# A change to a kernel

A Trainium2 kernel in raw Bass. Each change is traced through the code before it is run; then its result is given, and at the end why.

## The inputs

From the reference program:

~~~python
D_MODEL = 1024
BATCH = 1
SEQ = 256
DEPTH = 2
DEC_BATCH = 8
DEC_SEQ = 8
PAST_LEN = 2048
PAGE_SIZE = 128
MIX_WIDTH = D_MODEL
A_WIDTH = MIX_WIDTH // 2
B_WIDTH = MIX_WIDTH - A_WIDTH
CHUNK_A = 128
A_HEADS = 4
A_HEAD_DIM = A_WIDTH // A_HEADS
B_EXPAND = 128
B_HEADS = B_WIDTH // B_EXPAND
B_DK = B_EXPAND
B_DV = B_WIDTH // B_HEADS
B_QK = B_HEADS * B_DK
CHUNK_B = 64
IN_COLS = 2 * A_WIDTH + 2 * B_QK + 2 * B_WIDTH
SPLITS = [A_WIDTH, 2 * A_WIDTH, 2 * A_WIDTH + B_QK, 2 * A_WIDTH + 2 * B_QK, 2 * A_WIDTH + 2 * B_QK + B_WIDTH]
D_FF = 2816
N_EXPERTS = 8
TOP_K = 2
N_DENSE = (DEPTH + 1) // 2
N_MOE = DEPTH // 2
ALPHA = (2.0 * DEPTH) ** 0.25
BETA = (8.0 * DEPTH) ** -0.25
LN_EPS = 1e-5
RMS_EPS = 1e-6
kernel_name = "hymba_gmlp_hgrn2_deepnorm_adaln_moe_step"
_drawn_inputs = setup_inputs
def setup_inputs(seed: int = 0) -> dict:
    key = jax.random.key(seed)
    ks = jax.random.split(key, 32)
    def nrm(k, shape, scale):
        return jax.random.normal(k, shape, jnp.float32) * scale
    d = D_MODEL
    gate_offset = jnp.concatenate([jnp.zeros((2 * d,), jnp.float32), jnp.ones((d,), jnp.float32),
                                   jnp.zeros((2 * d,), jnp.float32), jnp.ones((d,), jnp.float32)])
    return {
        'x_prompt': nrm(ks[0], (BATCH, SEQ, d), 1.0),
        'x_sample': nrm(ks[1], (DEC_BATCH, DEC_SEQ, d), 1.0),
        'state_hgrn': nrm(ks[2], (DEPTH, DEC_BATCH, B_HEADS, B_DK, B_DV), 0.5),
        'c_prompt': nrm(ks[3], (BATCH, d), 1.0),
        'c_sample': nrm(ks[4], (DEC_BATCH, d), 1.0),
        'w_ada': nrm(ks[5], (DEPTH, d, 6 * d), 0.2 * d ** -0.5),
        'b_ada': nrm(ks[6], (DEPTH, 6 * d), 0.02) + gate_offset,
        'w_in': nrm(ks[7], (DEPTH, d, IN_COLS), d ** -0.5),
        'w_out': nrm(ks[8], (DEPTH, MIX_WIDTH, d), BETA * MIX_WIDTH ** -0.5),
        'a_ln_w': 1.0 + nrm(ks[9], (DEPTH, A_WIDTH), 0.02),
        'a_ln_b': nrm(ks[10], (DEPTH, A_WIDTH), 0.02),
        'a_ws': nrm(ks[11], (DEPTH, A_HEADS, CHUNK_A, CHUNK_A), CHUNK_A ** -0.5),
        'a_bs': 1.0 + nrm(ks[12], (DEPTH, A_HEADS, CHUNK_A), 0.02),
        'lb_logits': nrm(ks[13], (DEPTH, B_QK), 0.5),
        'b_norm_w': 1.0 + nrm(ks[14], (DEPTH, B_DV), 0.02),
        'ln1_w': 1.0 + nrm(ks[15], (DEPTH, d), 0.02),
        'ln1_b': nrm(ks[16], (DEPTH, d), 0.02),
        'ln2_w': 1.0 + nrm(ks[17], (DEPTH, d), 0.02),
        'ln2_b': nrm(ks[18], (DEPTH, d), 0.02),
        'w_ff_gate': nrm(ks[19], (N_DENSE, d, D_FF), d ** -0.5),
        'w_ff_up': nrm(ks[20], (N_DENSE, d, D_FF), d ** -0.5),
        'w_ff_down': nrm(ks[21], (N_DENSE, D_FF, d), BETA * D_FF ** -0.5),
        'w_router': nrm(ks[22], (N_MOE, d, N_EXPERTS), d ** -0.5),
        'e_gate': nrm(ks[23], (N_MOE, N_EXPERTS, d, D_FF), d ** -0.5),
        'e_up': nrm(ks[24], (N_MOE, N_EXPERTS, d, D_FF), d ** -0.5),
        'e_down': nrm(ks[25], (N_MOE, N_EXPERTS, D_FF, d), BETA * D_FF ** -0.5),
    }
def setup_inputs(seed=0):
    import zlib
    import numpy as np
    out = dict(_drawn_inputs(seed))
    spreads = {}
    factors = {'a_ln_w': 8.018, 'a_ln_b': 8.204, 'a_bs': 4.836, 'b_norm_w': 6.038}
    for name, (base, spread) in spreads.items():
        noise = np.random.default_rng([zlib.crc32(name.encode()), seed]).standard_normal(out[name].shape)
        drawn = base * np.exp(spread * noise) if base else spread * noise
        out[name] = __import__('jax').numpy.asarray(drawn.astype(out[name].dtype))
    for name, factor in factors.items():
        out[name] = (out[name] * factor).astype(out[name].dtype)
    return out
~~~

## The kernel

This version passes the check below. Parts that the changes do not touch are left out, as marked.

~~~python
from contextlib import ExitStack
import concourse.bass as bass
from concourse import mybir
ALU = mybir.AluOpType
ACT = mybir.ActivationFunctionType
AX = mybir.AxisListType
F32 = mybir.dt.float32
F32R = mybir.dt.float32r
I32 = mybir.dt.int32
P = 128
class Signal:
    def __init__(self, sem, per=1, base=0):
        self.sem, self.per, self.base = sem, per, base
    def at(self, turn, i=0):
        return turn * self.per + (self.base + i + 1)
def hybrid_trunk(nc, x_prompt, x_sample, state_hgrn, c_prompt, c_sample, w_ada, b_ada, w_in, w_out,
# ... lines 17 to 19 left out
    D = x_prompt.shape[2]
    TP = x_prompt.shape[1]
    NB, DS = x_sample.shape[0], x_sample.shape[1]
    TS = NB * DS
    T = TP + TS
    DEPTH = w_ada.shape[0]
    KD = D // P
    H = a_ws.shape[1]
    AW = H * P
    NE = w_router.shape[2]
# ... lines 30 to 32 left out
    NM = 6 * KD
    NC = 1 + NB
    TILES = [(0, P), (P, P), (TP, TS)]
    NT = len(TILES)
    VTILES = [(0, 0, P), (1, P, P), (2, TP, TS)]
# ... lines 38 to 40 left out
    CW = 256
# ... lines 42 to 47 left out
    WIN_ORDER = [6, 7, 4, 5, 8, 9, 2, 3, 0, 1, 10, 11]
    ADA_A = 2 * KD * P // CW
    NADA = 6 * D // CW
# ... lines 51 to 58 left out
    NEB = len(EB)
    parts = [w // CW for _, w in EB]
    MOE_ORDER = []
# ... lines 62 to 73 left out
    MOE_AT = {key: i for i, key in enumerate(MOE_ORDER)}
    NR = len(MOE_ORDER)
# ... lines 76 to 97 left out
    order = [("ada", i) for i in range(8)] + [("w", 0), ("w", 1), ("ada", 8)]
# ... lines 99 to 110 left out
    assert sorted(i for k, i in order if k == "ada") == list(range(NALL))
# ... lines 112 to 118 stand in the diff
            s = key[1] % 2 if key[0] == "w" else 2 + key[1] % 4
        else:
            if key == turned[0]:
# ... lines 122 to 130 left out
    with ExitStack() as ctx:
        def sb(name, shape, dt=F32, c=ctx):
            return c.enter_context(nc.sbuf_tensor(name, shape, dt))
        def signal(name, per=1, base=0):
            return Signal(ctx.enter_context(nc.semaphore(name)), per, base)
# ... lines 136 to 138 left out
        xT = sb("xT", [P, KD, T])
        ident = sb("ident", [P, P])
# ... lines 141 to 147 left out
        eps = sb("eps", [P, 3])
# ... lines 149 to 153 left out
        fold = sb("fold", [P, KD, NC])
        warm = sb("warm", [P, 1])
        modT = sb("modT", [P, NM, NC])
        wide = sb("wide", [P, 2 * CW])
# ... lines 158 to 163 stand in the diff
        act_hi = sb("act_hi", [P, KD, T], F32R, c=mixer)
# ... lines 165 to 167 left out
        with ExitStack() as c1:
# ... lines 169 to 176 left out
            S = sb("S", [P, H, T], c=c1)
# ... lines 178 to 198 left out
            ms, rs = vmv, vstat
# ... lines 200 to 205 stand in the diff
                lnx = sb("lnx", [P, 4, T], c=cx)
# ... lines 207 to 212 stand in the diff
            aa2 = sb("aa", [P, 2, 512], c=c2)
            sil, aa = (a[:].rearrange("p c n -> p (c n)")[:, 0:2 * T] for a in (sil2, aa2))
            lg = sb("lg", [P, 8, NT, NE], c=c2)
            cmp = sb("cmp", [P, 2, NT, NE, NE], c=c2)
            red = sb("red", [P, 8, NT], c=c2)
# ... lines 218 to 228 stand in the diff
                xg1 = [sb("xg1_hi", [P, KD, 2 * P], F32R, c=c4), sb("xg1_lo", [P, KD, 2 * P], F32R, c=c4)]
            dT_hi, dT_lo = ([a[:, 0:2 * T].rearrange("p (j t) -> p j t", t=T) for a in pair]
                            for pair in ((y_hi, tok_hi[:, 0, :]), (y_lo, tok_hi[:, 1, :])))
        with ExitStack() as c3:
            xtok = sb("xtok", [P, NT, D], c=c3)
            crow = sb("crow", [NC, D], c=c3)
            vrow = sb("vrow", [NV, DEPTH, P], c=c3)
# ... lines 236 to 246 stand in the diff
        crow_in = signal("crow_in")
# ... lines 248 to 331 left out
        x_ready = signal("x_ready", 2)
# ... lines 333 to 354 left out
        y_half = signal("y_half")
        NF = KD // 2
        gx_mm = signal("gx_mm", NE // 2 * NF)
        xg_hi_ready = signal("xg_hi_ready", NE // 2 * NF)
        xg_lo_ready = signal("xg_lo_ready", NE // 2 * NF)
        w_used = signal("w_used", NR)
        e_silu = signal("e_silu", NE * NEB)
        ea_ready = signal("ea_ready", NE * NEB)
# ... lines 363 to 375 stand in the diff
        out_T = signal("out_T", 2)
# ... lines 377 to 407 left out
        def expert_source(e, kind, b, i):
# ... lines 409 to 412 left out
            return tiled((e_gate if kind == "gate" else e_up)[0, e])[:, k0:k0 + nk, c0:c0 + w]
        def expert_slot(buf, s, kind, b):
            n = D if kind == "down" else EB[b][1]
# ... lines 416 to 421 stand in the diff
            return st[:].rearrange("p a b v -> p (a b v)") if s == RAW else kdsp[:]
        @block.sync
        def _(sp):
            def load(key, s, old):
# ... lines 426 to 429 left out
                what = ("ada",) + divmod(key[1], NADA) if key[0] == "ada" else split_keys[key[1]]
                sp.dma_start(slot_as(raw_slot(s), what[0]), chunk_source(*what)).then_inc(raw_in[s].sem, 16)
            sp.dma_start(crow[0:1, :], c_prompt).then_inc(crow_in.sem, 16)
            sp.dma_start(crow[1:NC, :], c_sample).then_inc(crow_in.sem, 16)
# ... lines 434 to 436 left out
            sp.dma_start(xtok[0:TS, 2, :], x_sample.rearrange("b s d -> (b s) d")).then_inc(x_in.sem, 16)
# ... lines 438 to 445 left out
            def expert_load(i, before_it):
                e, kind, b, part = MOE_ORDER[i]
# ... lines 448 to 462 left out
            for n, (half, t) in enumerate((half, t) for half in range(2) for t in range(NT)):
# ... lines 464 to 468 left out
                dst = y_prompt[0, t0:t0 + nt, cols] if t < 2 else y_sample.rearrange("b s d -> (b s) d")[:, cols]
                sp.dma_start(dst, xtok[0:nt, t, cols]).then_inc(outs.sem, 16)
            sp.wait_ge(outs.sem, 16 * 2 * NT)
        @block.gpsimd
        def _(pool):
            count = [0]
            def link(ins):
                count[0] += 1
                ins.then_inc(pool_link.sem, 1)
                pool.wait_ge(pool_link.sem, count[0])
            link(pool.memset(ident[:], 0.0))
            link(pool.affine_select(out=ident[:], in_=ident[:], compare_op=ALU.not_equal, fill=1.0, base=0,
                                    pattern=[[-1, P]], channel_multiplier=1))
# ... lines 482 to 485 left out
            for i, h in enumerate(LEVELS):
# ... lines 487 to 489 left out
                link(pool.affine_select(out=right, in_=one, compare_op=ALU.is_ge, fill=0.0, base=0,
                                        pattern=[[-2 * h, nb], [0, h]], channel_multiplier=1))
                link(pool.affine_select(out=right, in_=right, compare_op=ALU.is_ge, fill=0.0, base=h - 1,
                                        pattern=[[2 * h, nb], [0, h]], channel_multiplier=-1))
            link(pool.memset(keep[:], 1.0))
            link(pool.memset(keep[:, 0:TP].rearrange("p (a t) -> p a t", t=P)[:, :, 0:1], 0.0))
# ... lines 496 to 501 stand in the diff
                                    pattern=[[-DS, NB]], channel_multiplier=1))
            link(pool.affine_select(out=in_seq[:], in_=in_seq[:], compare_op=ALU.is_ge, fill=0.0, base=DS - 1,
                                    pattern=[[DS, NB]], channel_multiplier=-1))
            link(pool.tensor_tensor(in_half[:], in_seq[:, 0:NB // 2], in_seq[:, NB // 2:NB], ALU.add))
# ... lines 506 to 508 left out
            link(pool.affine_select(out=lower_e[:], in_=ones[:, 0:NE * NE].rearrange("p (i j) -> p i j", j=NE),
                                    compare_op=ALU.is_ge, fill=0.0, base=-1, pattern=[[1, NE], [-1, NE]],
                                    channel_multiplier=0))
            link(pool.memset(eps[:, 0:1], LN_EPS))
            link(pool.memset(eps[:, 2:3], 32.0 * 32.0 * LN_EPS))
            pool.memset(eps[:, 1:2], RMS_EPS).then_inc(consts.sem, 1)
            for l in range(DEPTH):
# ... lines 516 to 521 stand in the diff
                    pool.dma_start(states[h], state_hgrn[l, :, h].rearrange("b d v -> d b v")).then_inc(st_in[h].sem, 16)
# ... lines 523 to 527 left out
                pool.affine_select(out=wsT[:], in_=wsT[:], compare_op=ALU.is_ge, fill=0.0, base=0,
                                   pattern=[[0, H], [1, P]], channel_multiplier=-1).then_inc(ws_masked.sem, 1)
# ... lines 530 to 543 left out
                pool.dma_start(chunkv_sample[l].rearrange("b s a -> (b s) a"), vtok[0:TS, 2, :]).then_inc(cv_out.sem, 16)
# ... lines 545 to 549 left out
            pool.wait_ge(sp_out.sem, 16 * DEPTH)
            pool.wait_ge(cv_out.sem, 32 * DEPTH)
            for h in range(H):
                pool.wait_ge(st_out[h].sem, 16 * DEPTH)
            pool.affine_select(out=before[:], in_=ones[:], compare_op=ALU.is_ge, fill=0.0, base=-1,
                               pattern=[[1, P]], channel_multiplier=-1).then_inc(consts.sem, 1)
            pool.wait_ge(hs_ready.sem, hs_ready.at(DEPTH - 1, 7))
            pool.wait_ge(hp_ready.sem, hp_ready.at(DEPTH - 1, 7))
            for kk in range(KD):
                last = pool.tensor_scalar(xT[:, kk, :], xT[:, kk, :], lnA[:, DEPTH - 1, kk:kk + 1],
                                          lnA[:, DEPTH - 1, KD + kk:KD + kk + 1], ALU.mult, ALU.add)
# ... lines 561 to 566 stand in the diff
            pool.dma_start(ln_rows[:, 1, :], ln2_b[DEPTH - 1].partition_broadcast(P)).then_inc(fin_in.sem, 16)
# ... lines 568 to 578 left out
        def chunk_end(key):
            kind, l, c = key
# ... lines 581 to 595 left out
            return (6, 5 if ADA_A // 2 <= p < FREE_7 else 7)[p % 2]
# ... lines 597 to 604 stand in the diff
            n = VTILES[t][2]
# ... lines 606 to 608 left out
        def square_rows(i):
# ... lines 610 to 616 stand in the diff
            return (bank[1], bank[2]) if i else (bank[7], bank[6])
        @block.tensor
        def _(pe):
# ... lines 620 to 1041 left out
            def places():
                pe.wait_ge(sel_ready.sem, 1)
                pe.wait_ge(consts.sem, 3 + DEPTH)
# ... lines 1045 to 1059 left out
            def fill(rd, p, f):
                if p == 0:
# ... lines 1062 to 1068 stand in the diff
                else:
                    pe.wait_ge(xg_lo_ready.sem, xg_lo_ready.at(rd, NF * p + f - 1))
                b = bank[gather_bank(p, f)]
                for j in range(2):
                    kk = 2 * f + j
                    rows = [(tok_hi, 0), (tok_hi, 1), (tok_lo, 0), (tok_lo, 1), (tok_hi, 2)]
# ... lines 1075 to 1083 left out
            def gate_up(rd, e, kind, b, part):
# ... lines 1085 to 1091 left out
                if (kind, b) == ("gate", 0) and e % 2 == 0:
                    pe.wait_ge(xg_lo_ready.sem, xg_lo_ready.at(rd, NF * (e // 2) + NF // 2 * (part + 1) - 1))
# ... lines 1094 to 1100 left out
                last.then_inc(w_used.sem, 1)
            def turn(rd, e, b):
# ... lines 1103 to 1106 left out
                for j in range(EB[b][1] // P):
                    last = pe.transpose(bank[7][:, j * P:(j + 1) * P], aa2[:, b % 2, j * P:(j + 1) * P], ident[:])
                last.then_inc(eT_mm.sem, 1)
            def down(rd, e, b, part):
                wh, wl = slots(rd, e, "down", b, part)
# ... lines 1112 to 1118 stand in the diff
                        cols = slice(512 * half, 512 * half + 512)
                        last = split_mm(bank[5 + half][:, :], aT_hi[:, kt, :], aT_lo[:, kt, :], wh[:, j, cols], wl[:, j, cols],
                                        b == 0 and kt == 0, b == NEB - 1 and kt == EB[b][1] // P - 1, w_moves=True)
                last.then_inc(w_used.sem, 1)
            def last_down(rd):
# ... lines 1124 to 1126 left out
                for half in range(2):
                    cols = slice(512 * half, 512 * half + 512)
                    for j in range(2):
                        last = split_mm(bank[5 + half][:, :], aT_hi[:, j, :], aT_lo[:, j, :], wh[:, j, cols], wl[:, j, cols],
                                        False, j == 1, w_moves=True)
# ... lines 1132 to 1162 stand in the diff
                    more = e < NE - 2
# ... lines 1164 to 1174 left out
                    for b in range(1, NEB):
                        if b > 1:
                            turn(rd, e, b - 1)
# ... lines 1178 to 1213 stand in the diff
                experts(rd)
            def turn_out(m, t):
                _, t0, n = VTILES[t]
# ... lines 1217 to 1220 left out
            for m in range(KD):
                pe.wait_ge(x_added.sem, rounds * KD + (m // 4 * 4 + 4))
# ... lines 1223 to 1228 left out
        def _(act):
            links = [0]
            def link(ins):
                links[0] += 1
                ins.then_inc(act_link.sem, 1)
                act.wait_ge(act_link.sem, links[0])
# ... lines 1235 to 1324 left out
            for l in range(DEPTH):
# ... lines 1326 to 1331 left out
                for w in range(NWIN):
                    if w != 1:
                        make_hi(min(base + w + 2, base + NWIN - 1))
                    what, half = WIN_ORDER[w] // 2, WIN_ORDER[w] % 2
                    for i in [j for kk in range(KD) for j in group_ada.get((0, kk), [])] if (l, w) == (0, 0) else []:
                        ada_rows(i)
                    if w == 8:
                        act.wait_ge(tok_sum.sem, tok_sum.at(l, 3))
                        act.activation(vtok[0:TS, 2, :], vtok[0:TS, 2, :], ACT.Gelu).then_inc(v_sd.sem, 1)
# ... lines 1341 to 1343 left out
                    for m in range(NT if what in (1, 4) else 2):
# ... lines 1345 to 1347 left out
                        if what in (1, 4):
                            t0, n = TILES[m]
                            dst = (vtok if what == 1 else itok)[0:n, m, half * CW:(half + 1) * CW]
                            src, func = b[0:n, 0:CW], ACT.Gelu if what == 1 and m < 2 else ACT.Copy
                            if m == 2:
                                if w > 4:
                                    act.wait_ge(tok_sum.sem, tok_sum.at(l, w - 5))
                                act.activation(low_rows, b[TS:2 * TS, 0:CW], ACT.Copy)
                        else:
# ... lines 1357 to 1362 stand in the diff
                            ada_rows(i)
# ... lines 1364 to 1368 left out
                    if w == 2:
                        act.wait_ge(ws_T.sem, ws_T.at(l, 0))
                        act.activation(wsT[:].rearrange("p h t -> p (h t)"), bank[7][:, :], ACT.Copy).then_inc(ws_read.sem, 1)
                    if w == 1:
                        act.wait_ge(h_lo.sem, h_lo.at(l, 3))
                        act.activation(stack_r[:, :, 0:TS], act_hi[:, :, TP:T], ACT.Copy)
                        act.activation(stack_r[:, :, TS:2 * TS], act_lo[:, :, TP:T], ACT.Copy).then_inc(h_hi.sem, 1)
# ... lines 1376 to 1478 left out
            act.activation(spread[0:TS, 2, P - TS:P], ident[0:TS, 0:TS], ACT.Copy).then_inc(spread_ready.sem, 1)
            def gathered(rd, p, f):
                act.wait_ge(gx_mm.sem, gx_mm.at(rd, NF * p + f))
                act.activation(xg_hi[p % 2][:, 2 * f:2 * f + 2, :].rearrange("p k s -> p (k s)"),
                               bank[gather_bank(p, f)][:, :], ACT.Copy).then_inc(xg_hi_ready.sem, 1)
            def used(rd, e, kind, b, part):
# ... lines 1485 to 1487 left out
                act.wait_ge(w_used.sem, w_used.at(rd, i))
# ... lines 1489 to 1493 left out
            def turned(rd, e, b):
                n, w = NEB * e + b, EB[b][1]
                act.wait_ge(eT_mm.sem, eT_mm.at(rd, n))
                if n:
                    pe_, pb = divmod(n - 1, NEB)
# ... lines 1499 to 1514 stand in the diff
                for e in range(NE):
# ... lines 1516 to 1528 left out
                    for b in range(1, NEB):
# ... lines 1530 to 1538 left out
                        silu(rd, e, b)
# ... lines 1540 to 1549 stand in the diff
                        if b < NEB - 1:
# ... lines 1551 to 1559 left out
            rounds = act.value_load(rounds_i[0:1, 0:1], min_val=1, max_val=NT)
# ... lines 1561 to 1564 left out
            act.activation(fmv[:, :, 2], fmv[:, :, 1], ACT.Sqrt, bias=eps[:, 0:1]).then_inc(f_sd.sem, 1)
            act.wait_ge(f_rs.sem, 1)
            for n in POOL_OUT:
# ... lines 1568 to 1571 left out
                act.activation(xtok[0:nt, t, cols], xtok[0:nt, t, cols], ACT.Copy, scale=fmv[0:nt, t, 3:4]).then_inc(f_by_rs.sem, 1)
        @block.vector
        def _(dve):
            links = [0]
            def link(ins):
                links[0] += 1
                ins.then_inc(dve_link.sem, 1)
                dve.wait_ge(dve_link.sem, links[0])
# ... lines 1580 to 1593 left out
            def per_seq(m0, n=KD):
                return modT[:, m0:m0 + n, 1:NC].unsqueeze(3).to_broadcast([P, n, NB, DS])
            def samples(ap):
                return ap.rearrange("p k (b s) -> p k b s", s=DS)
# ... lines 1598 to 2016 left out
            dve.tensor_scalar(cnt[:, 9:10], cnt[:, 8:9], P + 0.5, 1.0, ALU.is_gt, ALU.add).then_inc(sc_read.sem, 1)
# ... lines 2018 to 2032 left out
            link(dve.tensor_tensor(lg[:, 1], lg[:, 1], over_e(2), ALU.mult))
            link(dve.tensor_tensor(lg[:, 4], lg[:, 1], sel, ALU.mult))
            link(dve.tensor_reduce(red[:, 3, :], lg[:, 4], AX.X, ALU.add))
# ... lines 2036 to 2042 stand in the diff
                dve.wait_ge(xg_hi_ready.sem, xg_hi_ready.at(rd, NF * p + f))
                ks = slice(2 * f, 2 * f + 2)
                dve.tensor_tensor(xg_lo[p % 2][:, ks, :].rearrange("p k s -> p (k s)"), bank[gather_bank(p, f)][:, :],
                                  xg_hi[p % 2][:, ks, :].rearrange("p k s -> p (k s)").bitcast(F32),
                                  ALU.subtract).then_inc(xg_lo_ready.sem, 1)
# ... lines 2048 to 2051 left out
            def gated(rd, e, b):
                n, w = NEB * e + b, EB[b][1]
                dve.wait_ge(w_used.sem, w_used.at(rd, MOE_AT[e, "up", b, parts[b] - 1]))
# ... lines 2055 to 2058 left out
            def turned(rd, e, b):
                w = EB[b][1]
                dve.wait_ge(ea_hi.sem, ea_hi.at(rd, NEB * e + b))
# ... lines 2062 to 2103 stand in the diff
                        expert_lo(rd, 1, 1)
                expert_lo(rd, 2, 2)
                for e in range(NE):
# ... lines 2107 to 2120 left out
                        weighted(rd, e - 1)
# ... lines 2122 to 2145 stand in the diff
                            dve.tensor_scalar(posm, posm, -float(P), None, ALU.add).then_inc(flushed.sem, 1)
                            dve.wait_ge(flushed.sem, flushed.at(rd, 0))
# ... lines 2148 to 2169 stand in the diff
                used(rd, NE - 1, "down", NEB - 2, 1)
                expert_lo(rd, NR, NR)
# ... lines 2172 to 2178 stand in the diff
            rounds = dve.value_load(rounds_i[0:1, 0:1], min_val=1, max_val=NT)
            with dve.Fori(0, rounds) as rd:
# ... lines 2181 to 2230 left out
~~~

## The check

Each version is built for the chip and then run in the instruction-level simulator with its race detector on. The run must end, and the outputs must be finite and agree with the reference within bounds. A version can fail by a data race, a semaphore race, a deadlock, NaN or inf, wrong values, a read of memory that it has not written, or a refusal by the build. The simulator fills memory that was never written with NaN and refuses most reads of bytes that still belong to an earlier tile.

## Change 1, to the kernel above

~~~diff
--- before.py
+++ after.py
@@ -112,7 +112,7 @@
     assert sorted(i for k, i in order if k == "w") == list(range(NSPLIT))
     turned = [("w", split_index["win", 1, c]) for c in WIN_ORDER[:2]] + [("ada", LATE_AT[1] + j) for j in range(LATE[1])]
     turned += [("w", split_index["win", 1, c]) for c in WIN_ORDER[2:4]]
-    TURNED = dict(zip(turned, (0, 1, 2, 3, 2, 3, 0, 2, 3, 1)))
+    TURNED = dict(zip(turned, (0, 1, 2, 3, 2, 3, 0, 2, 3, 0)))
     loads, landed, times, holds, ring = [], {}, [0] * (RAW + 2), [None] * (RAW + 2), 0
     for key in order:
         if key[1] < (NWIN if key[0] == "w" else NEARLY):
@@ -158,6 +158,8 @@
         nmean = wide[:, 0:T]
         low_rows = wide[0:TS, 0:CW]
         w_rt = sb("w_rt", [P, KD, NE])
+        row_of = sb("row_of", [P, NT + 1])
+        tick = sb("tick", [P, 1])
         V_ADA, V_LN1W, V_LN1B, V_LN2W, V_LN2B = 0, NM, NM + KD, NM + 2 * KD, NM + 3 * KD
         V_LB, V_BN = NM + 4 * KD, NM + 4 * KD + H
         mixer = ExitStack()
@@ -200,6 +202,8 @@
         with ExitStack() as c2:
             accT = sb("accT", [P, KD, T], c=c2)
             tok_hi = sb("tok_hi", [P, NT, D], F32R, c=c2)
+            with ExitStack() as cx:
+                zeros = sb("zeros", [P, D], c=cx)
             tok_lo = sb("tok_lo", [P, NT - 1, D], F32R, c=c2)
             with ExitStack() as cx:
                 squares4 = sb("squares4", [P, (NT * NE * P - 4 * T)], c=cx)
@@ -207,6 +211,8 @@
             with ExitStack() as cx:
                 ln_rows = sb("ln_rows", [P, 2, D], c=cx)
             G = sb("G", [P, NT, NE, P], F32R, c=c2)
+            with ExitStack() as cx:
+                y_two = sb("y_two", [P, 2, D], c=cx)
             y_hi = sb("y_hi", [P, D], F32R, c=c2)
             y_lo = sb("y_lo", [P, D], F32R, c=c2)
             sil2 = sb("sil", [P, 2, 512], c=c2)
@@ -218,11 +224,12 @@
             wslot = sb("wslot", [P, NE], c=c2)
             cnt = sb("cnt", [P, 16], c=c2)
             before = sb("before", [P, P], c=c2)
-            spread = sb("spread", [P, NT, P + 2 * NE], F32R, c=c2)
+            spread = sb("spread", [P, NT, P + 3 * NE], F32R, c=c2)
             lgT = sb("lgT", [NE, T], c=c2)
             fstat = sb("fstat", [P, NT, 2, 6], c=c2)
             fmv = sb("fmv", [P, NT, 4], c=c2)
             rounds_i = sb("rounds_i", [P, 1], I32, c=c2)
+            ids = sb("ids", [P, NE], I32, c=c2)
             with ExitStack() as c4:
                 hf = sb("hf", [P, KD, T], c=c4)
             with ExitStack() as c4:
@@ -236,11 +243,20 @@
             lt = sb("lt", [P, 8, H], c=c3)
         mixer.close()
         with ExitStack() as c5:
+            with ExitStack() as cx:
+                choice = sb("choice", [P, 4, D], c=cx)
             xg0 = [sb("xg0_hi", [P, KD, 2 * P], F32R, c=c5), sb("xg0_lo", [P, KD, 2 * P], F32R, c=c5)]
             aT_hi = sb("aT_hi", [P, 4, P], F32R, c=c5)
             aT_lo = sb("aT_lo", [P, 4, P], F32R, c=c5)
             GT = sb("GT", [P, T], F32R, c=c5)
         xg_hi, xg_lo = ([a[i] for a in (xg0, xg1)] for i in range(2))
+        y_rows = nc.dram_tensor("y_rows", [P + 2 * T, D], F32, kind="Internal").ap()
+        y_buf = [y_two[:, i, :] for i in range(2)]
+        back = [choice[:, 0:2, :], choice[:, 2:4, :],
+                accT[:].rearrange("p k t -> p (k t)")[:, 0:2 * D].rearrange("p (j d) -> p j d", d=D)]
+        gated_s = accT[:].rearrange("p k t -> p (k t)")[:, 2 * D:2 * D + KD * TS].rearrange("p (k s) -> p k s", s=TS)
+        Y_ZERO = 2 * T // P
+        Y_TURN = 16 * (NE - 1 + 4)
         banks = ctx.enter_context(nc.psum_tensor("bank", [P, 8, 512], F32))
         bank = [banks[:, i, :] for i in range(8)]
         rows_in = signal("rows_in")
@@ -363,13 +379,15 @@
         eT_mm = signal("eT_mm", NE * NEB)
         ea_hi = signal("ea_hi", NE * NEB)
         ea_lo = signal("ea_lo", NE * NEB)
-        yw_hi = signal("yw_hi", 2 * NE)
-        yw_lo = signal("yw_lo", 2 * NE)
+        yw_hi = signal("yw_hi", NE + 1)
+        yw_lo = signal("yw_lo", NE + 1)
         GT_mm = signal("GT_mm", NE)
-        GT_read = signal("GT_read", NE)
+        GT_read = signal("GT_read")
         wsl_ready = signal("wsl_ready", NE)
-        sc_mm = signal("sc_mm", NE * KD)
-        sc_read = signal("sc_read", NE * KD, base=1)
+        y_moved = signal("y_moved")
+        ticked = signal("ticked", NE)
+        sc_mm = signal("sc_mm", 2 * KD)
+        sc_read = signal("sc_read", 2 * KD, base=1)
         flushed = signal("flushed", 3)
         x_added = signal("x_added", KD, base=KD)
         fin_in = signal("fin_in")
@@ -416,6 +434,8 @@
             return buf[:, s, :].rearrange("p (k n) -> p k n", n=n)
         def moe_raw(i):
             return (MOE_RAW0 + i) % RAW
+        def y_free(rd, e):
+            return y_moved.sem, rd * Y_TURN + 16 * (Y_ZERO + (max(e - 1, 0) if e < NE - 1 else e))
         def raw_slot(s):
             if s < RAW:
                 return raw[:, s, :]
@@ -496,6 +516,10 @@
             link(pool.memset(keep[:, TP:T].rearrange("p (a t) -> p a t", t=DS)[:, :, 0:1], 0.0))
             link(pool.iota(col_iota[:], pattern=[[1, P]], base=0, channel_multiplier=0,
                            allow_small_or_imprecise_dtypes=True))
+            link(pool.iota(row_of[:, 0:NT], pattern=[[P, NT]], base=P, channel_multiplier=1,
+                           allow_small_or_imprecise_dtypes=True))
+            link(pool.iota(row_of[:, NT:NT + 1], pattern=[[P, 1]], base=0, channel_multiplier=1,
+                           allow_small_or_imprecise_dtypes=True))
             link(pool.tensor_copy(rep8[:].rearrange("p (b s) -> p b s", s=DS),
                                   ident[0:DS, 0:DS].unsqueeze(1).to_broadcast([DS, NB, DS])))
             link(pool.affine_select(out=in_seq[:], in_=ones[0:TS, 0:NB], compare_op=ALU.is_ge, fill=0.0, base=0,
@@ -516,6 +540,10 @@
                 if l == 0:
                     pool.wait_ge(hs_ready.sem, 1)
                 else:
+                    pool.wait_ge(x_ready.sem, x_ready.at(0, 0))
+                    link(pool.memset(zeros[:], 0.0))
+                    for i in range(Y_ZERO):
+                        pool.dma_start(y_rows[P * (i + 1):P * (i + 2), :], zeros[:]).then_inc(y_moved.sem, 16)
                     pool.wait_ge(x_ready.sem, x_ready.at(l - 1, 1))
                 pool.dma_start(ws[:], a_ws[l].rearrange("h t s -> t h s")).then_inc(prep_in.sem, 16)
                 def state_in(h):
@@ -561,6 +589,24 @@
             last.then_inc(x_ready.sem, 1)
             pool.wait_ge(rounds_ready.sem, 1)
             rounds = pool.value_load(rounds_i[0:1, 0:1], min_val=1, max_val=NT)
+            pool.wait_ge(y_moved.sem, 16 * Y_ZERO)
+            pool.tensor_tensor(tick[:], eps[:, 0:1], eps[:, 1:2], ALU.add).then_inc(ticked.sem, 1)
+            with pool.Fori(0, rounds) as rd:
+                for e in range(NE - 1):
+                    pool.wait_ge(wsl_ready.sem, wsl_ready.at(rd, e))
+                    pool.wait_ge(yw_hi.sem, yw_hi.at(rd, e))
+                    pool.wait_ge(yw_lo.sem, yw_lo.at(rd, e))
+                    pool.wait_ge(ticked.sem, ticked.at(rd, e))
+                    pool.tensor_tensor(tick[:], eps[:, 0:1], eps[:, 1:2], ALU.add).then_inc(ticked.sem, 1)
+                    pool.indirect_dma_start(y_rows, bass.IndirectOffsetOnAxis(ids[:, e:e + 1], 0), y_buf[e % 2],
+                                            None).then_inc(y_moved.sem, 16)
+                pool.wait_ge(*y_free(rd, NE - 1))
+                pool.wait_ge(ticked.sem, ticked.at(rd, NE - 1))
+                pool.tensor_tensor(tick[:], eps[:, 0:1], eps[:, 1:2], ALU.add).then_inc(ticked.sem, 1)
+                for dst, rows in ((back[0], P), (back[2], P + T)):
+                    pool.dma_start(dst, y_rows[rows:rows + TP, :].rearrange("(j p) d -> p j d", p=P)).then_inc(y_moved.sem, 16)
+                for j in range(2):
+                    pool.dma_start(back[1][0:TS, j, :], y_rows[P + TP + T * j:P + TP + T * j + TS, :]).then_inc(y_moved.sem, 16)
             pool.wait_ge(GT_mm.sem, rounds * NE)
             link(pool.tensor_tensor(ln_rows[:, 0, 0:1], eps[:, 0:1], eps[:, 1:2], ALU.add))
             pool.dma_start(ln_rows[:, 0, :], ln2_w[DEPTH - 1].partition_broadcast(P)).then_inc(fin_in.sem, 16)
@@ -597,8 +643,8 @@
         ada_wide = wide[:, 2 * CW - P:2 * CW]
         one_of_four = ident[:].rearrange("p (m c) -> p m c", m=4)[:, :, 0:NC]
         MOD_BEFORE = {ADA_A // 2: (0, 0), NADA // 2: (0, 1), NEARLY // 2: (1, 0), LATE_AT[2] // 2: (1, 1)}
-        def scatter_bank(e, m):
-            return (5, 7, 3, 4, 6)[m % 5] if e == NE - 1 else 0
+        def scatter_bank(m):
+            return (5, 7, 3, 4, 6)[m % 5]
         def gather_bank(p, f):
             return (0, 7, 3, 4)[f] if p == 0 else 0
         def score_rows(i, t):
@@ -610,7 +656,7 @@
             return [squares4[:, j * T:(j + 1) * T] for j in range(4)] if i else [lnx[:, j, :] for j in range(2)]
         sel, comb, posm = lg[:, 3], lg[:, 5], lg[:, 6]
         TOP_K = 2
-        MW = P + 2 * NE
+        MW = P + 3 * NE
         NROWS = 7 * DEPTH + 1
         HI_AHEAD = 2
         def sum_banks(i):
@@ -1062,7 +1108,6 @@
                     if f % 2 == 0:
                         pe.wait_ge(h2_lo.sem, NT * (f // 2 + 1))
                 elif f % 2 == 0:
-                    pe.wait_ge(GT_read.sem, GT_read.at(rd, 2 * p - 2 + f // 2))
                     pe.wait_ge(wsl_ready.sem, wsl_ready.at(rd, 2 * p - 2 + f // 2))
                     if p == 1 and f == 0:
                         pe.wait_ge(G_ready.sem, G_ready.at(rd, 1))
@@ -1112,7 +1157,8 @@
                 if part == 0:
                     pe.wait_ge(ea_lo.sem, ea_lo.at(rd, NEB * e + b))
                     if b == 0 and e:
-                        pe.wait_ge(yw_lo.sem, yw_lo.at(rd, 2 * (e - 1) + 1))
+                        pe.wait_ge(yw_hi.sem, yw_hi.at(rd, e - 1))
+                        pe.wait_ge(yw_lo.sem, yw_lo.at(rd, e - 1))
                 for j in range(2):
                     kt = 2 * part + j
                     for half in range(2):
@@ -1132,31 +1178,45 @@
                     last.then_inc(*((w_used.sem, 1) if half else (y_half.sem, 1)))
             def token_map(rd, e):
                 if e:
-                    pe.wait_ge(sc_read.sem, sc_read.at(rd, KD * e - 1))
-                if e == 0:
+                    pe.wait_ge(wsl_ready.sem, wsl_ready.at(rd, e - 1))
+                    if e < NE - 1:
+                        pe.wait_ge(xg_lo_ready.sem, xg_lo_ready.at(rd, NF * ((e + 1) // 2) + 2 * ((e - 1) % 2) + 1))
+                else:
                     pe.wait_ge(spread_ready.sem, 2)
                 for t, t0, n in VTILES:
-                    last = pe.matmul(bank[0][:, MW * t + P - n:MW * (t + 1)], G[0:n, t, e, :], spread[0:n, t, P - n:MW],
-                                     start=True, stop=True)
+                    if e == NE - 1:
+                        last = pe.matmul(bank[0][:, MW * t + P - n:MW * (t + 1)], G[0:n, t, e, :], spread[0:n, t, P - n:MW],
+                                         start=True, stop=True)
+                    else:
+                        last = pe.matmul(bank[0][:, 0:MW - P], G[0:n, t, e, :], spread[0:n, t, P:MW],
+                                         start=(t == 0), stop=(t == NT - 1))
                 last.then_inc(GT_mm.sem, 1)
-            def scatter(rd, e, m):
-                b = bank[scatter_bank(e, m)]
+            def turn_sums(rd, m):
+                if m:
+                    pe.wait_ge(sc_read.sem, sc_read.at(rd, m - 1))
+                else:
+                    pe.wait_ge(GT_read.sem, GT_read.at(rd))
+                    pe.wait_ge(wsl_ready.sem, wsl_ready.at(rd, NE - 1))
+                    pe.wait_ge(flushed.sem, flushed.at(rd, 1))
+                for t, t0, n in VTILES:
+                    z = back[t // 2][0:n, t % 2, m * P:(m + 1) * P]
+                    last = pe.transpose(bank[0][:, t0:t0 + n], z, ident[0:n, 0:n])
+                last.then_inc(sc_mm.sem, 1)
+            def scatter(rd, m):
+                b = bank[scatter_bank(m)]
                 if m == 0:
-                    pe.wait_ge(GT_read.sem, GT_read.at(rd, e))
-                    pe.wait_ge(wsl_ready.sem, wsl_ready.at(rd, e))
-                    if e < NE - 2:
-                        pe.wait_ge(xg_lo_ready.sem, xg_lo_ready.at(rd, NF * (e // 2 + 1) + 2 * (e % 2) + 1))
-                elif e < NE - 1 or m >= 5:
-                    pe.wait_ge(sc_read.sem, sc_read.at(rd, KD * e + m - (1 if e < NE - 1 else 5)))
-                if m == 1 and e == NE - 1:
+                    pe.wait_ge(GT_read.sem, GT_read.at(rd))
+                elif m >= 5:
+                    pe.wait_ge(sc_read.sem, sc_read.at(rd, KD + m - 5))
+                if m == 1:
                     pe.wait_ge(ea_ready.sem, ea_ready.at(rd, NE * NEB - 1))
                 if m % 4 == 0:
-                    pe.wait_ge(yw_lo.sem, yw_lo.at(rd, 2 * e + m // 4))
+                    pe.wait_ge(yw_lo.sem, yw_lo.at(rd, NE - 1 + m // 4))
                 pe.matmul(b[:, 0:T], y_hi[:, m * P:(m + 1) * P], GT[:], start=True, stop=False)
                 pe.matmul(b[:, 0:T], y_lo[:, m * P:(m + 1) * P], GT[:], start=False, stop=True).then_inc(sc_mm.sem, 1)
             def experts(rd):
                 pe.wait_ge(G_ready.sem, G_ready.at(rd, 0))
-                pe.wait_ge(sc_read.sem, rd * (NE * KD) + 1)
+                pe.wait_ge(sc_read.sem, rd * (2 * KD) + 1)
                 for f in range(NF):
                     fill(rd, 0, f)
                 for e in range(NE):
@@ -1178,36 +1238,33 @@
                         gate_up(rd, e, "gate", b, 0)
                         if b == 1:
                             turn(rd, e, 0)
-                        if b == 2 and e:
-                            scatter(rd, e - 1, 5)
+                        back_here = e == NE - 1 and b in (3, 4)
                         if b in (3, 4) and more:
                             fill(rd, e // 2 + 1, 2 * (e % 2) + b - 3)
+                        if back_here:
+                            turn_sums(rd, 4 * (b - 3))
                         if parts[b] == 2:
                             gate_up(rd, e, "gate", b, 1)
-                        if b < 3 and e:
-                            scatter(rd, e - 1, 6 * (b - 1))
+                        if back_here:
+                            turn_sums(rd, 4 * (b - 3) + 1)
                         gate_up(rd, e, "up", b, 0)
-                        if b < 3 and e:
-                            scatter(rd, e - 1, 6 * (b - 1) + 1)
+                        if back_here:
+                            turn_sums(rd, 4 * (b - 3) + 2)
                         if parts[b] == 2:
                             gate_up(rd, e, "up", b, 1)
-                        if b == 1 and e:
-                            scatter(rd, e - 1, 2)
+                        if back_here:
+                            turn_sums(rd, 4 * (b - 3) + 3)
                         if b == 2:
                             token_map(rd, e)
                         if b < NEB - 1:
                             down(rd, e, b - 1, 0)
-                            if b == 1 and e:
-                                scatter(rd, e - 1, 3)
                             down(rd, e, b - 1, 1)
-                            if b == 1 and e:
-                                scatter(rd, e - 1, 4)
                 down(rd, NE - 1, NEB - 2, 0)
                 turn(rd, NE - 1, NEB - 1)
                 down(rd, NE - 1, NEB - 2, 1)
                 last_down(rd)
                 for m in range(KD):
-                    scatter(rd, NE - 1, m)
+                    scatter(rd, m)
             pe.wait_ge(rounds_ready.sem, 1)
             rounds = pe.value_load(rounds_i[0:1, 0:1], min_val=1, max_val=NT)
             with pe.Fori(0, rounds) as rd:
@@ -1357,6 +1414,8 @@
                             t = 2 * half + m
                             dst = {0: ug[:, t, :], 2: q[:, t, :], 3: fe[:, t, :], 5: ug[:, H + t, :]}[what]
                             src = b[:, 0:T]
+                            if (l, what, t) == (1, 2, 0):
+                                act.wait_ge(y_moved.sem, 16 * Y_ZERO)
                             func = {0: ACT.Gelu, 2: ACT.Silu, 3: ACT.Sigmoid, 5: ACT.Silu}[what]
                         act.activation(dst, src, func).then_inc(proj_read.sem, 1)
                         for i in group_ada.get((w, m), []) if l == 0 and w > 1 else []:
@@ -1499,16 +1558,17 @@
                     act.wait_ge(w_used.sem, w_used.at(rd, MOE_AT[pe_, "down", pb, min(parts[pb], w // (2 * P)) - 1]))
                 act.activation(aT_hi[:].rearrange("p j s -> p (j s)")[:, 0:w], bank[7][:, 0:w], ACT.Copy).then_inc(ea_hi.sem, 1)
             def weighted(rd, e):
-                if e:
-                    act.wait_ge(sc_mm.sem, sc_mm.at(rd, KD * e - 1))
                 act.wait_ge(wsl_ready.sem, wsl_ready.at(rd, e))
+                act.wait_ge(*y_free(rd, e))
+                if e < NE - 1:
+                    act.activation(y_buf[e % 2][:, 0:512], bank[5][:, :], ACT.Copy, scale=wslot[:, e:e + 1]).then_inc(yw_hi.sem, 1)
+                    return
                 for half in range(2):
-                    if e == NE - 1:
-                        act.wait_ge(*((w_used.sem, w_used.at(rd, MOE_AT[e, "down", NEB - 1, 0])) if half else (y_half.sem, y_half.at(rd))))
+                    act.wait_ge(*((w_used.sem, w_used.at(rd, MOE_AT[e, "down", NEB - 1, 0])) if half else (y_half.sem, y_half.at(rd))))
                     act.activation(y_hi[:, 512 * half:512 * half + 512], bank[5 + half][:, :], ACT.Copy,
                                    scale=wslot[:, e:e + 1]).then_inc(yw_hi.sem, 1)
             def experts(rd):
-                act.wait_ge(sc_read.sem, rd * (NE * KD) + 1)
+                act.wait_ge(sc_read.sem, rd * (2 * KD) + 1)
                 for f in range(NF):
                     gathered(rd, 0, f)
                 expert_hi(rd, HI_AHEAD, SPL - 1)
@@ -1540,10 +1600,8 @@
                         used(rd, e, "up", b, 0)
                         if parts[b] == 2:
                             used(rd, e, "up", b, 1)
-                        if b == 2:
+                        if b == 2 and e == NE - 1:
                             act.wait_ge(GT_mm.sem, GT_mm.at(rd, e))
-                            if e:
-                                act.wait_ge(sc_mm.sem, sc_mm.at(rd, KD * e - 1))
                             act.activation(GT[:, 0:TP].rearrange("p (t n) -> p t n", n=P),
                                            bank[0][:, 0:2 * MW].rearrange("p (t n) -> p t n", n=MW)[:, :, 0:P], ACT.Copy)
                             act.activation(GT[:, TP:T], bank[0][:, 2 * MW + P - TS:2 * MW + P], ACT.Copy).then_inc(GT_read.sem, 1)
@@ -2036,7 +2094,9 @@
             link(dve.reciprocal(red[:, 4, :], red[:, 3, :]))
             link(dve.tensor_tensor(comb, lg[:, 4], over_e(4), ALU.mult))
             link(dve.tensor_copy(spread[:, :, P:P + NE], comb))
-            dve.tensor_tensor(spread[:, :, P + NE:MW], comb, spread[:, :, P:P + NE].bitcast(F32),
+            dve.scalar_tensor_tensor(spread[:, :, P + 2 * NE:MW], lg[:, 2], float(T), row_of[:, 0:NT].unsqueeze(2)
+                                     .to_broadcast([P, NT, NE]), ALU.mult, ALU.add)
+            dve.tensor_tensor(spread[:, :, P + NE:P + 2 * NE], comb, spread[:, :, P:P + NE].bitcast(F32),
                               ALU.subtract).then_inc(spread_ready.sem, 1)
             expert_lo(0, 0, 0)
             def gathered(rd, p, f):
@@ -2062,42 +2122,47 @@
                 dve.tensor_tensor(aT_lo[:].rearrange("p j s -> p (j s)")[:, 0:w], bank[7][:, 0:w],
                                   aT_hi[:].rearrange("p j s -> p (j s)")[:, 0:w].bitcast(F32), ALU.subtract).then_inc(ea_lo.sem, 1)
             def weighted(rd, e):
+                dve.wait_ge(*y_free(rd, e))
+                if e < NE - 1:
+                    dve.tensor_scalar(y_buf[e % 2][:, 512:D], bank[6][:, :], wslot[:, e:e + 1], None, ALU.mult).then_inc(yw_lo.sem, 1)
+                    return
                 for half in range(2):
                     cols = slice(512 * half, 512 * half + 512)
-                    dve.wait_ge(yw_hi.sem, yw_hi.at(rd, 2 * e + half))
+                    dve.wait_ge(yw_hi.sem, yw_hi.at(rd, e + half))
                     dve.scalar_tensor_tensor(y_lo[:, cols], bank[5 + half][:, :], wslot[:, e:e + 1], y_hi[:, cols].bitcast(F32),
                                              ALU.mult, ALU.subtract).then_inc(yw_lo.sem, 1)
-            def scattered(rd, e, m):
-                dve.wait_ge(sc_mm.sem, sc_mm.at(rd, KD * e + m))
-                b = bank[scatter_bank(e, m)]
-                if e == NE - 1:
-                    gt = 5 * KD + m
-                    dve.scalar_tensor_tensor(xT[:, m, 0:TP], b[:, 0:TP], modT[:, gt, 0:1], xT[:, m, 0:TP], ALU.mult, ALU.add)
-                    dve.tensor_tensor(accT[:, m, TP:T].rearrange("p (b s) -> p b s", s=DS), b[:, TP:T].rearrange("p (b s) -> p b s", s=DS),
-                                      modT[:, gt, 1:NC].unsqueeze(2).to_broadcast([P, NB, DS]), ALU.mult).then_inc(sc_read.sem, 1)
-                    if m % 4 == 3:
-                        ks = slice(m - 3, m + 1)
-                        dve.wait_ge(sc_read.sem, sc_read.at(rd, KD * e + m))
-                        dve.tensor_tensor(xT[:, ks, TP:T], xT[:, ks, TP:T], accT[:, ks, TP:T], ALU.add).then_inc(x_added.sem, 4)
-                elif e:
-                    dve.wait_ge(sc_read.sem, sc_read.at(rd, KD * (e - 1) + m))
-                    dve.tensor_tensor(accT[:, m, :], accT[:, m, :], b[:, 0:T], ALU.add).then_inc(sc_read.sem, 1)
-                else:
-                    dve.tensor_copy(accT[:, m, :], b[:, 0:T]).then_inc(sc_read.sem, 1)
-            def flush_prompt(rd, ms):
-                dve.wait_ge(x_ready.sem, x_ready.at(DEPTH - 1, 0))
-                dve.wait_ge(sc_read.sem, sc_read.at(rd, KD * (NE - 2) + KD - 1))
-                for m in ms:
-                    dve.scalar_tensor_tensor(xT[:, m, 0:TP], accT[:, m, 0:TP], modT[:, 5 * KD + m, 0:1], xT[:, m, 0:TP],
-                                             ALU.mult, ALU.add)
-            def flush_samples(rd):
-                dve.tensor_tensor(samples(accT[:, :, TP:T]), samples(accT[:, :, TP:T]), per_seq(5 * KD),
-                                  ALU.mult).then_inc(flushed.sem, 1)
-                dve.wait_ge(flushed.sem, flushed.at(rd, 1))
-                dve.tensor_tensor(xT[:, :, TP:T], xT[:, :, TP:T], accT[:, :, TP:T], ALU.add).then_inc(flushed.sem, 1)
-                dve.wait_ge(flushed.sem, flushed.at(rd, 2))
+            def slot_rows(rd, e):
+                dve.wait_ge(GT_mm.sem, GT_mm.at(rd, e))
+                dve.tensor_reduce(wslot[:, e:e + 1], bank[0][:, 0:2 * NE].rearrange("p (g e) -> p g e", e=NE)[:, :, e], AX.X, ALU.add)
+                dve.tensor_tensor(ids[:, e:e + 1], bank[0][:, 2 * NE + e:2 * NE + e + 1], row_of[:, NT:NT + 1],
+                                  ALU.max).then_inc(wsl_ready.sem, 1)
+            def sum_choices(rd):
+                dve.wait_ge(y_moved.sem, rd * Y_TURN + (16 * Y_ZERO + Y_TURN))
+                dve.tensor_tensor(back[0], back[0], back[2], ALU.add)
+                dve.tensor_tensor(back[1][0:TS, 0, :], back[1][0:TS, 0, :], back[1][0:TS, 1, :], ALU.add).then_inc(flushed.sem, 1)
+            def gated_add(b, m):
+                gt = 5 * KD + m
+                dve.scalar_tensor_tensor(xT[:, m, 0:TP], b[:, 0:TP], modT[:, gt, 0:1], xT[:, m, 0:TP], ALU.mult, ALU.add)
+                dve.tensor_tensor(gated_s[:, m, :].rearrange("p (b s) -> p b s", s=DS), b[:, TP:T].rearrange("p (b s) -> p b s", s=DS),
+                                  modT[:, gt, 1:NC].unsqueeze(2).to_broadcast([P, NB, DS]), ALU.mult).then_inc(sc_read.sem, 1)
+            def sums_added(rd, m):
+                dve.wait_ge(sc_mm.sem, sc_mm.at(rd, m))
+                if m == 0:
+                    dve.wait_ge(x_ready.sem, x_ready.at(DEPTH - 1, 0))
+                gated_add(bank[0], m)
+                if m == KD - 1:
+                    dve.wait_ge(sc_read.sem, sc_read.at(rd, m))
+                    dve.tensor_tensor(xT[:, :, TP:T], xT[:, :, TP:T], gated_s, ALU.add).then_inc(flushed.sem, 1)
+                    dve.wait_ge(flushed.sem, flushed.at(rd, 2))
+            def scattered(rd, m):
+                dve.wait_ge(sc_mm.sem, sc_mm.at(rd, KD + m))
+                gated_add(bank[scatter_bank(m)], m)
+                if m % 4 == 3:
+                    ks = slice(m - 3, m + 1)
+                    dve.wait_ge(sc_read.sem, sc_read.at(rd, KD + m))
+                    dve.tensor_tensor(xT[:, ks, TP:T], xT[:, ks, TP:T], gated_s[:, ks, :], ALU.add).then_inc(x_added.sem, 4)
             def experts(rd):
-                dve.wait_ge(sc_read.sem, rd * (NE * KD) + 1)
+                dve.wait_ge(sc_read.sem, rd * (2 * KD) + 1)
                 for f in range(NF):
                     gathered(rd, 0, f)
                     if f == NF - 2:
@@ -2122,24 +2187,23 @@
                     for b in range(1, NEB):
                         if b > 1:
                             turned(rd, e, b - 1)
-                        if b == 2 and e:
-                            scattered(rd, e - 1, 5)
+                        back_here = e == NE - 1 and b in (3, 4)
                         used(rd, e, "gate", b, 0)
                         if b == 1:
                             turned(rd, e, 0)
                         if b in (3, 4) and more:
                             gathered(rd, e // 2 + 1, 2 * (e % 2) + b - 3)
-                        if b < 3 and e:
-                            scattered(rd, e - 1, 6 * (b - 1))
+                        if back_here:
+                            sums_added(rd, 4 * (b - 3))
                         if parts[b] == 2:
                             used(rd, e, "gate", b, 1)
-                        if b < 3 and e:
-                            scattered(rd, e - 1, 6 * (b - 1) + 1)
+                        if back_here:
+                            sums_added(rd, 4 * (b - 3) + 1)
                         if parts[b] == 1:
                             gated(rd, e, b)
                         used(rd, e, "up", b, 0)
-                        if e == NE - 1 and b in (3, 4):
-                            flush_prompt(rd, range(4 * (b - 3), 4 * (b - 2)))
+                        if back_here:
+                            sums_added(rd, 4 * (b - 3) + 2)
                         if e == 0 and b in (1, 2):
                             mark_slots(b + 1)
                         if e == 4 and b == 1:
@@ -2148,22 +2212,19 @@
                             mark_slots(0)
                         if parts[b] == 2:
                             gated(rd, e, b)
-                            if b == 1 and e:
-                                scattered(rd, e - 1, 2)
                             used(rd, e, "up", b, 1)
-                        if b == 2:
-                            dve.wait_ge(GT_read.sem, GT_read.at(rd, e))
-                            dve.tensor_reduce(wslot[:, e:e + 1], bank[0][:, 0:NT * MW].rearrange("p (t n) -> p t n", n=MW)[:, :, P:MW]
+                        if back_here:
+                            sums_added(rd, 4 * (b - 3) + 3)
+                        if b == 2 and e < NE - 1:
+                            slot_rows(rd, e)
+                        if b == 2 and e == NE - 1:
+                            dve.wait_ge(GT_read.sem, GT_read.at(rd))
+                            dve.tensor_reduce(wslot[:, e:e + 1], bank[0][:, 0:NT * MW].rearrange("p (t n) -> p t n", n=MW)[:, :, P:P + 2 * NE]
                                               .rearrange("p t (g e) -> p t g e", e=NE)[:, :, :, e], AX.XY,
                                               ALU.add).then_inc(wsl_ready.sem, 1)
-                        if e == NE - 1 and b == 4:
-                            flush_samples(rd)
+                            sum_choices(rd)
                         if b < NEB - 1:
-                            if b == 1 and e:
-                                scattered(rd, e - 1, 3)
                             used(rd, e, "down", b - 1, 0)
-                            if b == 1 and e:
-                                scattered(rd, e - 1, 4)
                             used(rd, e, "down", b - 1, 1)
                 used(rd, NE - 1, "down", NEB - 2, 0)
                 turned(rd, NE - 1, NEB - 1)
@@ -2172,7 +2233,7 @@
                 used(rd, NE - 1, "down", NEB - 1, 0)
                 weighted(rd, NE - 1)
                 for m in range(KD):
-                    scattered(rd, NE - 1, m)
+                    scattered(rd, m)
                 dve.wait_ge(x_added.sem, x_added.at(rd, KD - 1))
             dve.memset(fmv[:], 1.0).then_inc(x_added.sem, KD)
             dve.wait_ge(rounds_ready.sem, 1)
~~~

### Trace

1. Hunks in order.
- `TURNED`: last value 1 becomes 0.
- New SBUF: `row_of`, `tick`, `zeros` (aliases `tok_lo`), `y_two` (aliases `y_hi`/`y_lo`), `ids`, `choice` (aliases `xg0`); `spread` and `MW` grow to P+24 = 152.
- New DRAM `y_rows` [768, 1024]; views `y_buf`, `back`, `gated_s`; `Y_ZERO` = 5, `Y_TURN` = 176.
- Signals: `yw_hi`/`yw_lo` per 9, `sc_mm`/`sc_read` per 16, `GT_read` per 1; new `y_moved`, `ticked`; helper `y_free`.
- Pool: two iotas, zero fill of `y_rows`, a round loop of indirect scatters and four read-back DMAs.
- PE: `fill` loses a `GT_read` wait; `token_map` shrinks for e<7; new `turn_sums`; `scatter` only for expert 7.
- ACT: a `y_moved` wait in layer 1; `weighted` writes `y_buf`; GT copy only for e=7.
- DVE: row-index columns of `spread`, `slot_rows`, `sum_choices`, `sums_added`, `scattered`.

2. `TURNED`. The keys are 2 win, `LATE[1]` ada, 2 win; with ten values the last two win chunks now both take slot 0 (positions 6, 8, 9 hold 0, 3, 0, so positions 6 and 9 share a slot; position 8 holds 3). The first reading is corrected: the last win chunk takes the slot of the ada chunk at position 6, after it. The loop keeps `times` and `holds` per slot and `load` takes an `old` argument. The lines that turn this into waits are left out.

3. Zero fill. `zeros` is memset after `x_ready.at(0, 0)` = 1, `link` waits for it, then five DMAs write rows 128..767 and raise `y_moved` to 80. `zeros` lies over mixer memory in the position of `tok_lo`. ACT waits `y_moved >= 80` before writing `q` at `(1, 2, 0)`, which covers `q`. Which other mixer tensors share those 4 KiB is decided by left-out allocations. At 80 no other DMA on `y_moved` has been issued, because pool waits `16 * Y_ZERO` before its loop, so that wait has one meaning.

4. Scatter count in round 0. `y_free(0, e)` = 80 + 16·max(e−1, 0) for e<7, and 80 + 112 = 192 for e=7.
- e=0, 1: wait 80, both buffers are fresh.
- e=2: wait 96, scatter 0 done, `y_buf[0]` free.
- e=6: wait 160, scatters 0..4 done, `y_buf[0]` last read by scatter 4.
- e=7: wait 192, all seven done before `y_hi`/`y_lo` are overwritten.
After four read-backs the value is 192 + 64 = 256 = 80 + 176, matching `sum_choices`. The arithmetic agrees.

5. Can different increments meet 96? All scatters increment one semaphore. The Trainium skill, DMA: Bandwidth & Descriptors, warns that with two DMAs in flight on one semaphore the later one's engines can fill the count. Scatter 1 is issued only after `yw_hi.at(rd, 1)`, `yw_lo.at(rd, 1)` and `ticked.at(rd, 1)`. `weighted(1)` waits only for 80, so it does not imply that scatter 0 has landed. The pool loop holds no wait on `y_moved` between scatters 0..6. `ticked` counts the completion of a pool `tensor_tensor` issued before the DMA, not of the DMA. So scatter 1 is not ordered after scatter 0 completes. The waiter `weighted(2)` at 96 does not precede scatter 1's issue either: nothing in the pool loop for e=1 waits on `weighted(2)`. The wait for 96 can therefore be met by scatter 0's sixteen, by scatter 1's sixteen, or by a mixture.

6. The same at a middle trip and the end. `weighted(4)` waits 128: scatters 0, 1, 2 intended. Scatter 3 is issued after `weighted(3)`, which waited 112 only; scatter 2 and scatter 3 are unordered, and 128 can come from 0, 1, 3. `weighted(6)` at 160 has the pair 4, 5. Pool's own wait for 192 and the wait for 256 are full counts of everything issued and are unambiguous. If 96 is met by scatter 1, ACT's write to `y_buf[0][:, 0:512]` overlaps scatter 0's read, so the data race follows from the semaphore fault.

7. Scatter against scatter in DRAM. `ids` = max(row sum, partition index). An empty slot gives its own partition p, so rows 0..127 are dump rows, unique within one DMA. Scatter 0 and scatter 1 both write dump row p wherever both experts leave slot p empty. With 320 tokens, top 2 and 8 experts, the mean load is 80 of 128, so the high slots are empty for both. Both DMAs also name the whole `y_rows` as destination. By step 5 nothing orders the two, so this is an unordered write-after-write on DRAM, met when scatter 1 runs, before `weighted(2)` waits.

8. `ticked`. Per is 8; the pre-loop tick gives 1 = `at(0, 0)`. Each trip waits for the previous tick and adds one; eight per round, ending at 9 = `at(1, 0)`. This orders only the writes of `tick`.

9. Row indices. `row_of[:, t]` = 128 + 128t + p, plus `lg[:, 2]`·320; the maximum is 128 + 319 + 320 = 767, inside 768 rows, if `lg[:, 2]` is 0 or 1; its writer is left out. Iota also fills tile 2 partitions above 63, which `spread[0:n, ...]` does not read. Read-back rows 128..383, 448..703, 384..447 and 704..767 were all zero-filled.

10. Bank 0. `token_map(e)` waits `wsl_ready.at(e-1)`, raised by the second `slot_rows` instruction, and for e=1 `xg_lo_ready` index 4·1+0+1 = 5, the fill of expert 0 at b=4. The three matmuls accumulate with `start=(t == 0)` into 24 columns. `fill` at b=3 waits `wsl_ready.at(2p-2+f//2)` = expert e; the dropped `GT_read` wait stood beside it. ACT's `scale=wslot` relies on `wsl_ready` from the instruction after the reduce on the same queue. `turn_sums(0)` waits `GT_read`, `wsl_ready.at(7)` and `flushed.at(1)`; later m wait `sc_read.at(m-1)`. Closed.

11. Progress at e=7, b=2. `sum_choices` needs 256, which needs scatter 6, which needs `weighted(6)`; DVE issues that earlier in expert 7 (`weighted(rd, e - 1)`). `sc_mm` counts 8 + 8 = 16 per round and `flushed` 3. `choice` over `xg0` is written after 192; `xg0` last serves experts 4 and 5, whose matmuls precede `weighted(6)`. No cycle appears.

12. Weighing. Two faults come from one gap: no completion wait between consecutive scatters. The DRAM overlap of scatter 0 and scatter 1 comes first in time; it depends on how indirect destinations are compared, and the Trainium skill does not say. The ambiguous wait at 96 follows one expert later and holds on every schedule. Since the dump rows really coincide and the overlap is met earlier, the forecast is a data race, with a semaphore race close behind.

Verdict before the run: it fails with a data race (chance of passing: 24 in 100).

### Result

The version failed with a data race.

~~~text
RaceCondition: Single-core race (core 0)
WRITE(y_rows) without proper synchronization with prior op WRITE(y_rows) that updates y_moved to 96, but this WRITE only waited on y_moved >= 80. Both are SDMA packets (numbered per (queue, engine) ring, over the whole run, in the order their producers registered them): prior is packet #35 on SWDGE queue 0 (qPoolDynamic) engine 9; current is packet #36 on SWDGE queue 0 (qPoolDynamic) engine 9: same ring (engine 9), but no packet from #35 up to (not including) #36 carries DMB or WB, and a bit on the later packet itself orders nothing before it. Remedy: DMB or WB on the earlier packet (or one be [cut]
Prior Instruction I-1586 :  PL DMACopy out=[dt.float32@y_rows_set:[[1024, 768], [1, 1024]]] in=[dt.float32@y_two_set:[[2048, 128], [1, 1024]], dt.int32@ids_set:[[8, 128], [1, 1]], R[Pool_last_index_1584]] queue=qPoolDynamic mode=Copy oob_is_err=True cce_op=AluOpType.bypass single_packet=False ant_dge_precooked=False  update:S[y_moved]+=16
Current Instruction I-1598 :  PL DMACopy out=[dt.float32@y_rows_set:[[1024, 768], [1, 1024]]] in=[dt.float32@y_two_set+1024:[[2048, 128], [1, 1024]], dt.int32@ids_set+1:[[8, 128], [1, 1]], R[Pool_last_index_1596]] queue=qPoolDynamic mode=Copy oob_is_err=True cce_op=AluOpType.bypass single_packet=False ant_dge_precooked=False  update:S[y_moved]+=16
~~~

## Trying a fix

Step 7 found it: I-1586 is scatter 0 (`ids` column 0), which takes `y_moved` to 96; I-1598 is scatter 1, ordered only by 80. The pool must await each preceding scatter, which also cures the ambiguous waits of steps 5 and 6. The message is cut after the ring remedy.

~~~diff
--- before.py
+++ after.py
@@ -597,4 +597,5 @@
                     pool.wait_ge(yw_hi.sem, yw_hi.at(rd, e))
                     pool.wait_ge(yw_lo.sem, yw_lo.at(rd, e))
+                    pool.wait_ge(y_moved.sem, rd * Y_TURN + 16 * (Y_ZERO + e))
                     pool.wait_ge(ticked.sem, ticked.at(rd, e))
                     pool.tensor_tensor(tick[:], eps[:, 0:1], eps[:, 1:2], ALU.add).then_inc(ticked.sem, 1)
~~~

The waits are 80, 96, up to 176 in round 0, each the full count of everything issued before, so scatters are serial and later increments follow those counted by `y_free`. Trip 0 of a next round waits 256, after the read-backs. Each wait names only earlier DMAs, so no cycle arises. The risk is a hidden fault, in aliasing of `zeros` or `choice`, or in stale `y_rows` when a second round runs. Chance of passing: 73 in 100.

The patched version passed the check.

The run bears out the cure of the reported race. No message had reported the early pass of 96; that it is gone follows from the new wait, which leaves one scatter in flight at a time. The version was not run on a chip. It gives up the overlap of consecutive scatters. The pass suggests that only one round ran. By the printed lines `y_rows` is zeroed only before `pool.Fori`, while every round reads it back, so a second round likely adds old rows again; zeroing per round would mend that, from bytes other than those of `zeros`, which `tok_lo` owns by then.

## Why change 1 failed

Two DMAs that write the same bytes of a DRAM tensor need a completion wait between them for their order to be fixed, because even one ring does not order a write after a write. That is the Trainium skill's rule in DMA: Bandwidth & Descriptors. Before the change no expert's result went through DRAM: matmuls put it into PSUM by token, VectorE added it from there into `accT` or, for the last expert, into `xT`, and `sc_mm` and `sc_read` ordered each step. For the second fault, increments not counted by a wait must follow it, or follow those it counts.

On a chip the dump-row overlap is harmless: read-backs start at row `P` = 128. The same missing wait leaves scatters 0 and 1 in flight on one semaphore, so 96 can pass early and `weighted` can overwrite `y_buf[0]` under scatter 0; that page reports this kind of early pass on trn2 (not run here).

The trace in hindsight. The forecast was right. Steps 5 and 7 decided it: no `y_moved` wait between scatters, both writing `y_rows`. The result settles step 12's doubt as far as the verdict goes: the two indirect writes are reported, though the message does not show whether they were compared by row or by whole tensor.

Step 2 is false at first: "both take slot 0"; their values in `TURNED` are 3 and 0, so they take different slots, as it then corrects. Steps 2, 3 and 9 rested on left-out lines, and so in part did step 11, since `gate_up`'s reading lines are not all printed; step 7's empty slots rested on a mean load.

The second fault, the ambiguous 96, is gone in the patched version: one scatter is in flight at a time, so each threshold has one meaning.

To carry over. When a loop issues several indirect DMAs into one DRAM tensor on one semaphore, ask whether two of them can write the same bytes, as dump rows do here, and whether a wait counts only some of them. Where two write the same bytes and nothing else orders them, the later must wait for the earlier one's full completion count; where a wait counts only some of them, the others must follow that wait, or follow those it counts; a tick from a compute instruction on the same queue is no DMA completion.
